# A change to a kernel

A Trainium2 kernel in Tile. Each change is traced through the code before it is run; then its result is given, and at the end why.

## The inputs

From the reference program:

~~~python
D_MODEL = 1024
BATCH = 1
SEQ = 512
DEPTH = 2
HEAD_DIM = 64
N_BRANCH = 4
BRANCH_WIDTH = D_MODEL // N_BRANCH
POOL_WINDOWS = (2, 4, 8, 16)
N_POOL_GROUPS = len(POOL_WINDOWS)
POOL_GROUP = BRANCH_WIDTH // N_POOL_GROUPS
CONV_K = 3
MOBA_HEADS = BRANCH_WIDTH // HEAD_DIM
MOBA_BLOCK = 256
MOBA_TOPK = 3
MOBA_Q_CHUNK = 64
FOX_HEADS = BRANCH_WIDTH // HEAD_DIM
FOX_Q_BLOCK = 128
D_FF = 4 * D_MODEL
ROPE_THETA = 500000.0
ROPE_DIM = HEAD_DIM // 4
ALPHA = (2 * DEPTH) ** 0.25
BETA = (8 * DEPTH) ** -0.25
LN_EPS = 1e-5
FORGET_BIAS_INIT = 2.0
IN_SPLIT_WIDTHS = (BRANCH_WIDTH,) * 10 + (FOX_HEADS, N_BRANCH * D_MODEL)
IN_WIDTH = 10 * BRANCH_WIDTH + FOX_HEADS + N_BRANCH * D_MODEL
FORGET_COL0 = 10 * BRANCH_WIDTH
kernel_name = "hybrid_parallel_pool_conv_moba_fox_block"
_drawn_inputs = setup_inputs
def setup_inputs(seed: int = 0) -> dict:
    key = jax.random.key(seed)
    ks = jax.random.split(key, 24)
    f32 = jnp.float32
    nrm = lambda k, shape, s: jax.random.normal(k, shape, f32) * s
    x = jax.random.normal(ks[0], (BATCH, SEQ, D_MODEL), f32)
    c = jax.random.normal(ks[1], (BATCH, D_MODEL), f32)
    offsets = jax.random.randint(ks[2], (BATCH, 1), 0, 1024, dtype=jnp.int32)
    positions = jnp.arange(SEQ, dtype=jnp.int32)[None, :] + offsets
    w_ada = nrm(ks[3], (DEPTH, D_MODEL, 6 * D_MODEL), D_MODEL ** -0.5)
    b_ada = nrm(ks[4], (DEPTH, 6 * D_MODEL), 0.01)
    w_in = nrm(ks[5], (DEPTH, D_MODEL, IN_WIDTH), D_MODEL ** -0.5)
    b_in_raw = nrm(ks[6], (DEPTH, IN_WIDTH), 0.01)
    forget_b = FORGET_BIAS_INIT + nrm(ks[7], (DEPTH, FOX_HEADS), 0.1)
    b_in = jnp.concatenate([b_in_raw[:, :FORGET_COL0], forget_b,
                            b_in_raw[:, FORGET_COL0 + FOX_HEADS:]], axis=-1)
    w_pool = nrm(ks[8], (DEPTH, N_POOL_GROUPS, POOL_GROUP, POOL_GROUP), POOL_GROUP ** -0.5)
    pool_scale = 1.0 + nrm(ks[9], (DEPTH, BRANCH_WIDTH), 0.02)
    conv_w = nrm(ks[10], (DEPTH, CONV_K, BRANCH_WIDTH), CONV_K ** -0.5)
    w_branch = nrm(ks[11], (DEPTH, N_BRANCH, BRANCH_WIDTH, D_MODEL), BRANCH_WIDTH ** -0.5)
    w_o = nrm(ks[12], (DEPTH, D_MODEL, D_MODEL), BETA * D_MODEL ** -0.5)
    ln1_g = 1.0 + nrm(ks[13], (DEPTH, D_MODEL), 0.02)
    ln1_b = nrm(ks[14], (DEPTH, D_MODEL), 0.02)
    w_up = nrm(ks[15], (DEPTH, D_MODEL, D_FF), D_MODEL ** -0.5)
    b_up = nrm(ks[16], (DEPTH, D_FF), 0.01)
    w_down = nrm(ks[17], (DEPTH, D_FF, D_MODEL), BETA * D_FF ** -0.5)
    ln2_g = 1.0 + nrm(ks[18], (DEPTH, D_MODEL), 0.02)
    ln2_b = nrm(ks[19], (DEPTH, D_MODEL), 0.02)
    return {"x": x, "c": c, "positions": positions, "w_ada": w_ada, "b_ada": b_ada,
            "w_in": w_in, "b_in": b_in, "w_pool": w_pool, "pool_scale": pool_scale,
            "conv_w": conv_w, "w_branch": w_branch, "w_o": w_o, "ln1_g": ln1_g, "ln1_b": ln1_b,
            "w_up": w_up, "b_up": b_up, "w_down": w_down, "ln2_g": ln2_g, "ln2_b": ln2_b}
def setup_inputs(seed=0):
    import zlib
    import numpy as np
    out = dict(_drawn_inputs(seed))
    spreads = {}
    factors = {'b_ada': 3.251, 'pool_scale': 22.263, 'b_up': 8.0}
    for name, (base, spread) in spreads.items():
        noise = np.random.default_rng([zlib.crc32(name.encode()), seed]).standard_normal(out[name].shape)
        drawn = base * np.exp(spread * noise) if base else spread * noise
        out[name] = __import__('jax').numpy.asarray(drawn.astype(out[name].dtype))
    for name, factor in factors.items():
        out[name] = (out[name] * factor).astype(out[name].dtype)
    return out
~~~

## The kernel

This version passes the check below.

~~~python
from contextlib import ExitStack
import concourse.bass as bass
import concourse.tile as tile
from concourse import mybir
from concourse._compat import with_exitstack
F32 = mybir.dt.float32
F32R = mybir.dt.float32r
BF16 = mybir.dt.bfloat16
I32 = mybir.dt.int32
AF = mybir.ActivationFunctionType
ALU = mybir.AluOpType
AX = mybir.AxisListType
PSUM = bass.MemoryType.PSUM
P = 128
D = 1024
T = 512
NT = T // P
KD = D // P
DEPTH = 2
FF = 4096
ALPHA = (2 * DEPTH) ** 0.25
EPS = 1e-5
C_MASK, C_TRI, C_ROT, C_IDENT, C_ICNT, C_IW, C_INV = 0, 128, 256, 384, 512, 544, 546
NCONST = 547
UNITS = 23
RAW_BUFS = 2
WHL_BUFS = 4
WHB_BUFS = 3
AW_BUFS = 2
T2_BUFS = 5
NH = 4
MOD_ACT = 2
O_OUTER = 4
D_OUTER = 28
@with_exitstack
def decoder_kernel(ctx, tc, x, c, positions, w_ada, b_ada, w_in, b_in, w_pool, pool_scale, conv_w,
                   w_branch, w_o, ln1_g, ln1_b, w_up, b_up, w_down, ln2_g, ln2_b, consts, out):
    nc = tc.nc
    V, S, G, TE = nc.vector, nc.scalar, nc.gpsimd, nc.tensor
    cp = ctx.enter_context(tc.tile_pool(name="cp", bufs=1))
    up = ctx.enter_context(tc.tile_pool(name="up", bufs=UNITS))
    wp = ctx.enter_context(tc.tile_pool(name="wp", bufs=1))
    tp = ctx.enter_context(tc.tile_pool(name="tp", bufs=T2_BUFS))
    sp = ctx.enter_context(tc.tile_pool(name="sp", bufs=6))
    pp = ctx.enter_context(tc.tile_pool(name="pp", bufs=1, space=PSUM))
    cnt = [0]
    def nm(s):
        cnt[0] += 1
        return f"{s}_{cnt[0]}"
    def unit(shape=(P, 1024), dt=F32):
        return up.tile(list(shape), dt, tag="unit", name=nm("unit"))
    def t2(n=512, dt=F32):
        return tp.tile([P, n], dt, tag="t2", name=nm("t2"))
    def small(n=1, tag="s1"):
        return sp.tile([P, n], F32, tag=tag, name=nm("s"))
    PB = {"mm": 3, "br": 1, "S": 2, "tr": 2}
    def bank(tag):
        return pp.tile([P, 512], F32, tag=tag, name=nm("ps_" + tag), bufs=PB[tag])
    def rd(ap):
        return ap.bitcast(F32)
    def split(hi, lo, src):
        S.copy(hi, src)
        V.tensor_tensor(lo, src, rd(hi), op=ALU.subtract)
    def mm3(ps, wh, wl, ah, al, first, last):
        TE.matmul(ps, wh, ah, start=first, stop=False)
        TE.matmul(ps, wh, al, start=False, stop=False)
        TE.matmul(ps, wl, ah, start=False, stop=last)
    def load(dst, src):
        ins = nc.sync.dma_start(dst, src)
        if ordered[0]:
            tc.keep_in_program_order(ins)
            ordered[1] = ins.ins.name
        else:
            tc.add_manual_dep(ins.ins, ordered[1], mybir.DependencyInfo(
                mybir.DependencyClass.NoSync, mybir.DependencyReason.DATA), reason="after the start")
        return ins
    ordered = [True, None]
    later = []
    def flush_stores():
        while later:
            load(*later.pop(0))
    c8 = cp.tile([KD, P], F32, name="c8")
    cst = cp.tile([P, NCONST], F32, name="cst")
    S.dma_start(c8, c[0].rearrange("(r p) -> r p", p=P))
    S.dma_start(cst, consts)
    xs = [unit() for _ in range(NT)]
    for i in range(NT):
        load(xs[i], x[0, i * P:(i + 1) * P, :])
    ident = cst[:, C_IDENT:C_IDENT + P]
    mhalf = cp.tile([P, 1], F32, name="mhalf")
    G.memset(mhalf, -0.5)
    uT = wp.tile([P, KD, 2, T], F32R, name="uT")
    HALF = [slice(0, 512), slice(512, 1024)]
    scol, ccol = cp.tile([P, KD], F32, name="scol"), cp.tile([P, KD], F32, name="ccol")
    ps = bank("tr")
    TE.transpose(ps[:, :KD], c8, ident[:KD, :KD])
    V.tensor_copy(ccol, ps[:, :KD])
    S.activation(scol, ccol, AF.Tanh, scale=0.5)
    V.tensor_scalar(scol, scol, 1.0, 0.5, op0=ALU.add, op1=ALU.mult)
    V.tensor_tensor(scol, scol, ccol, op=ALU.mult)
    def mean_rstd(xt, sums):
        nmean, rstd = small(), small()
        if len(sums) == 2:
            V.tensor_scalar(nmean, sums[0], sums[1], -1.0 / D, op0=ALU.add, op1=ALU.mult)
        else:
            V.tensor_scalar(nmean, sums[0], -1.0 / D, None, op0=ALU.mult)
        S.activation(t2(1024, BF16), xt, AF.Square, bias=nmean, accum_out=rstd)
        return nmean, rstd
    def finish_rstd(rstd):
        V.tensor_scalar(rstd, rstd, 1.0 / D, EPS, op0=ALU.mult, op1=ALU.add)
        G.tensor_tensor(rstd, rstd, mhalf, op=ALU.pow)
    for i, xt in enumerate(xs):
        sums = small()
        if i % 2 == 0:
            V.tensor_scalar(t2(1024, BF16), xt, 1.0, 0.0, op0=ALU.mult, op1=ALU.add, accum_out=sums)
        else:
            S.activation(t2(1024, BF16), xt, AF.Copy, accum_out=sums)
        nmean, rstd = mean_rstd(xt, [sums])
        finish_rstd(rstd)
        V.tensor_tensor(nmean, nmean, rstd, op=ALU.mult)
        if i % 2 == 0:
            V.tensor_scalar(xt, xt, rstd, nmean, op0=ALU.mult, op1=ALU.add)
        else:
            S.activation(xt, xt, AF.Identity, bias=nmean, scale=rstd)
    identb = cp.tile([P, P], BF16, name="identb")
    maskb = cp.tile([P, P], BF16, name="maskb")
    tri = cp.tile([P, P], F32R, name="tri")
    rot = cp.tile([P, P], F32R, name="rot")
    ones = cp.tile([P, P], F32R, name="ones")
    V.tensor_scalar(ones, ident, 0.0, 1.0, op0=ALU.mult, op1=ALU.add)
    V.tensor_copy(identb, ident)
    V.tensor_copy(maskb, cst[:, C_MASK:C_MASK + P])
    V.tensor_copy(tri, cst[:, C_TRI:C_TRI + P])
    V.tensor_copy(rot, cst[:, C_ROT:C_ROT + P])
    B_IN, B_GATE, B_UP, B_CONV, B_PS, B_ADA = 0, 18, 50, 82, 88, 90
    ADA_ROW = {0: B_ADA, 1: B_ADA + 8, 3: B_ADA + 16, 4: B_ADA + 24}
    cols, hgate, qbias, stage = [], [], [], []
    def bias_rows(l):
        st = unit()[:, 0:P]
        stage.append(st)
        G.memset(st, 0.0)
        def rows(dst, src, n):
            load(st[dst:dst + n, :], src.rearrange("(r p) -> r p", p=P))
        rows(B_ADA, b_ada[l, 0:2 * D], 16)
        rows(B_ADA + 16, b_ada[l, 3 * D:5 * D], 16)
        rows(B_IN, b_in[l, 0:2304], 18)
        rows(B_GATE, b_in[l, 2564:6660], 32)
        rows(B_UP, b_up[l], 32)
        load(st[B_CONV:B_CONV + 6, :], conv_w[l].rearrange("k (t p) -> (k t) p", p=P))
        rows(B_PS, pool_scale[l], 2)
    def bias_columns(l):
        st = stage[l]
        ps = bank("tr")
        TE.transpose(ps[:, :P], st, ident)
        cl = cp.tile([P, P], F32, name=f"cols{l}")
        V.tensor_copy(cl, ps[:, :P])
        for ch in (1, 4):
            a = cl[:, ADA_ROW[ch]:ADA_ROW[ch] + KD]
            V.tensor_scalar(a, a, 1.0, None, op0=ALU.add)
        cols.append(cl)
        hg = cp.tile([P, 32], F32, name=f"hgate{l}")
        V.tensor_scalar(hg, cl[:, B_GATE:B_GATE + 32], 0.5, None, op0=ALU.mult)
        hgate.append(hg)
        qb = cp.tile([P, 18], F32, name=f"qb{l}")
        V.tensor_scalar(qb, cl[:, 0:18], 0.125, None, op0=ALU.mult)
        qbias.append(qb)
    dp = ctx.enter_context(tc.tile_pool(name="dp", bufs=1, space=bass.MemoryType.DRAM))
    xmid = dp.tile([2, T, D], F32, name="xmid")
    csd = dp.tile([P, 2, T], F32, name="csd")
    def rotary_tables():
        cossin = unit((P, 2, T))
        COS, SIN = cossin[:, 0], cossin[:, 1]
        posi = t2(dt=I32)
        S.dma_start(posi, positions.broadcast_to([P, T]))
        ang, kk = t2(), t2()
        V.tensor_copy(ang, posi)
        V.tensor_scalar(ang, ang, cst[:, C_INV:C_INV + 1], None, op0=ALU.mult)
        MAGIC = 12582912.0
        V.tensor_scalar(kk, ang, 0.15915494309189535, MAGIC, op0=ALU.mult, op1=ALU.add)
        V.tensor_scalar(kk, kk, MAGIC, None, op0=ALU.subtract)
        for part in (6.28125, 0.0019350051879882812, 3.0199159819812327e-07):
            V.scalar_tensor_tensor(ang, kk, -part, ang, op0=ALU.mult, op1=ALU.add)
        V.tensor_scalar(ang, ang, 3.1415925, -3.1415925, op0=ALU.min, op1=ALU.max)
        S.activation(SIN, ang, AF.Sin)
        S.activation(kk, ang, AF.Sin, scale=0.5)
        V.tensor_tensor(kk, kk, kk, op=ALU.mult)
        V.tensor_scalar(COS, kk, -2.0, 1.0, op0=ALU.mult, op1=ALU.add)
        S.dma_start(csd, cossin)
        return COS, SIN
    adac = [[None] * 6 for _ in range(DEPTH)]
    gate_row = [[None] * 6 for _ in range(DEPTH)]
    def ada_cols(l, ch, t0, hl, n, ps, c0):
        for t in range(n):
            for a in range(2):
                TE.matmul(ps[:, c0 + 2 * t:c0 + 2 * t + 2], hl[:, a, t * P:(t + 1) * P], ones[:, 0:2],
                          start=(a == 0), stop=(a == 1))
        b = cols[l][:, ADA_ROW[ch] + t0:ADA_ROW[ch] + t0 + n]
        V.tensor_tensor(adac[l][ch][:, t0:t0 + n], ps[:, c0:c0 + 2 * n].rearrange("p (t a) -> p t a", a=2)[:, :, 0], b,
                        op=ALU.add)
    def ada_chunk(l, ch):
        acc = unit()
        gate = ch in (2, 5)
        if gate:
            G.memset(acc, 0.0)
            load(acc[0:1, :], b_ada[l:l + 1, ch * D:(ch + 1) * D])
        for h in range(2):
            for k in range(KD):
                aw = wp.tile([P, 512], F32, tag="aw", name=nm("aw"), bufs=AW_BUFS)
                c0 = ch * D + h * 512
                load(aw, w_ada[l, k * P:(k + 1) * P, c0:c0 + 512])
                a = acc[:, h * 512:h * 512 + 512]
                if k == 0 and not gate:
                    V.tensor_scalar(a, aw, scol[:, 0:1], None, op0=ALU.mult)
                else:
                    V.scalar_tensor_tensor(a, aw, scol[:, k:k + 1], a, op0=ALU.mult, op1=ALU.add)
                yield
        hl = [unit((P, 2, 512), F32R) for _ in range(2)]
        for h in range(2):
            split(hl[h][:, 0], hl[h][:, 1], acc[:, h * 512:h * 512 + 512])
        if gate:
            row = unit()
            for h in range(2):
                ps = bank("br")
                TE.matmul(ps, ones, hl[h][:, 0], start=True, stop=False)
                TE.matmul(ps, ones, hl[h][:, 1], start=False, stop=True)
                S.copy(row[:, h * 512:h * 512 + 512], ps)
            gate_row[l][ch] = row
        else:
            ps = bank("br")
            adac[l][ch] = cp.tile([P, KD], F32, name=f"ada{l}_{ch}")
            for h in range(2):
                ada_cols(l, ch, 4 * h, hl[h], 4, ps, 8 * h)
    pending = []
    def ada_step(n=1):
        for _ in range(n):
            while pending:
                try:
                    next(pending[0])
                    break
                except StopIteration:
                    pending.pop(0)
    def ada_flush():
        while pending:
            ada_step()
    def norm_tail(xt, grow, gb, bb, ps):
        sums = [small(), small()]
        for h in range(2):
            cs = HALF[h]
            V.tensor_tensor(ps[h], ps[h], grow[:, cs], op=ALU.mult)
            V.scalar_tensor_tensor(xt[:, cs], xt[:, cs], ALPHA, ps[h], op0=ALU.mult, op1=ALU.add,
                                   accum_out=sums[h])
        nmean, rstd = mean_rstd(xt, sums)
        t = unit()
        V.scalar_tensor_tensor(t, xt, nmean, gb, op0=ALU.add, op1=ALU.mult)
        finish_rstd(rstd)
        sums = [small(), small()]
        for h in range(2):
            cs = HALF[h]
            V.scalar_tensor_tensor(xt[:, cs], t[:, cs], rstd, bb[:, cs], op0=ALU.mult, op1=ALU.add,
                                   accum_out=sums[h])
        return sums
    def modulate(l, sc, sh, xt, sums, i):
        nmean, rstd = mean_rstd(xt, sums)
        finish_rstd(rstd)
        V.tensor_tensor(nmean, nmean, rstd, op=ALU.mult)
        xn = unit()
        for h in range(2):
            if h == 0:
                S.activation(xn[:, HALF[h]], xt[:, HALF[h]], AF.Identity, bias=nmean, scale=rstd)
            else:
                V.tensor_scalar(xn[:, HALF[h]], xt[:, HALF[h]], rstd, nmean, op0=ALU.mult, op1=ALU.add)
            ps = bank("tr")
            for j in range(4):
                k = 4 * h + j
                TE.transpose(ps[:, j * P:(j + 1) * P], xn[:, k * P:(k + 1) * P], ident)
            for j in range(4):
                k = 4 * h + j
                src, dst = ps[:, j * P:(j + 1) * P], xn[:, k * P:(k + 1) * P]
                b, a = adac[l][sh][:, k:k + 1], adac[l][sc][:, k:k + 1]
                if j % MOD_ACT != 1:
                    S.activation(dst, src, AF.Identity, bias=b, scale=a)
                else:
                    V.tensor_scalar(dst, src, a, b, op0=ALU.mult, op1=ALU.add)
            v = xn[:, HALF[h]].rearrange("p (k t) -> p k t", t=P)
            split(uT[:, 4 * h:4 * h + 4, 0, i * P:(i + 1) * P], uT[:, 4 * h:4 * h + 4, 1, i * P:(i + 1) * P], v)
    def load_raw(shape, parts, tag="raw"):
        raw = wp.tile([P] + list(shape), F32, tag=tag, name=nm(tag), bufs=RAW_BUFS)
        for dst, src in parts:
            last_load[0] = load(dst(raw), src)
        return raw
    last_load = [None]
    def whl(shape):
        return wp.tile([P] + list(shape), F32R, tag="whl", name=nm("whl"), bufs=WHL_BUFS)
    def kcols(w, c0, n):
        return w[:, c0:c0 + n].rearrange("(k p) m -> p k m", p=P)
    def col_weights(w, c0, n=256):
        raw = load_raw((KD, n), [(lambda r: r, kcols(w, c0, n))])
        for j in range(n // P):
            t = whl((2, KD, P))
            split(t[:, 0], t[:, 1], raw[:, :, j * P:(j + 1) * P])
            yield t
    def project(w, tiles, evac, nh):
        heads = []
        for ci, c0 in enumerate(tiles):
            for j, t in enumerate(col_weights(w, c0)):
                idx = 2 * ci + j
                if idx < nh:
                    ps = bank("mm" if idx < PB["mm"] else "br")
                    for k in range(KD):
                        mm3(ps[:, 0:256], t[:, 0, k], t[:, 1, k], uT[:, k, 0, 0:256], uT[:, k, 1, 0:256],
                            k == 0, k == KD - 1)
                    heads.append((idx, ps, t))
                    if len(heads) == nh:
                        for i2, p2, tt in heads:
                            for k in range(KD):
                                mm3(p2[:, 256:512], tt[:, 0, k], tt[:, 1, k], uT[:, k, 0, 256:512],
                                    uT[:, k, 1, 256:512], k == 0, k == KD - 1)
                            evac(i2, p2)
                else:
                    ps = bank("mm")
                    for k in range(KD):
                        mm3(ps, t[:, 0, k], t[:, 1, k], uT[:, k, 0], uT[:, k, 1], k == 0, k == KD - 1)
                    evac(idx, ps)
                if idx >= nh + 1:
                    flush_stores()
                ada_step(ada_rate[0])
    ada_rate = [2]
    def evac_split(dst, ps, bias):
        S.activation(dst[:, 0], ps, AF.Identity, bias=bias)
        V.scalar_tensor_tensor(dst[:, 1], ps, bias, rd(dst[:, 0]), op0=ALU.add, op1=ALU.subtract)
    def token_values(l, c0, n):
        w = w_in[l]
        vb = sp.tile([P, 260], F32, tag="vb", name=nm("vb"), bufs=2)
        load(vb[:, :n], b_in[l:l + 1, c0:c0 + n].broadcast_to([P, n]))
        raw = load_raw((KD, n), [(lambda r: r, kcols(w, c0, n))])
        th, tl = whl((KD, n)), whl((KD, n))
        split(th, tl, raw)
        vh, vl = unit((P, NT, 256), F32R), unit((P, NT, 256), F32R)
        z = None
        if n > 256:
            z = small(16, "z")
        for i in range(NT):
            ps = bank("mm")
            cs = slice(i * P, (i + 1) * P)
            for k in range(KD):
                mm3(ps[:, :n], uT[:, k, 0, cs], uT[:, k, 1, cs], th[:, k], tl[:, k], k == 0, k == KD - 1)
            vt = t2()
            V.tensor_tensor(vt[:, :n], ps[:, :n], vb[:, :n], op=ALU.add)
            split(vh[:, i], vl[:, i], vt[:, 0:256])
            if z is not None:
                V.tensor_copy(z[:, 4 * i:4 * i + 4], vt[:, 256:260])
        return vh, vl, z
    def attention(qs, ks, vh, vl, bias):
        ys = []
        for pr in range(2):
            y = unit((P, 2, T), F32R)
            ys.append(y)
            for hh in range(2):
                h = 2 * pr + hh
                hp = slice(64 * hh, 64 * hh + 64)
                vs = slice(P * pr, P * pr + P)
                pta = unit((P, 2, 2, 256), F32R)
                ptb = [unit((P, 4, 256), F32R) for _ in range(2)]
                pts = [[pta[:, a], ptb[a]] for a in range(2)]
                for a in range(2):
                    G.memset(rd(pts[a][0][:, 1, 0:P]), 0.0)
                    G.memset(rd(pts[a][1][:, 3, 0:P]), 0.0)
                for i in range(NT):
                    nv = P * (i + 1)
                    n = max(256, nv)
                    qc = slice(i * P, (i + 1) * P)
                    sps = bank("S")
                    TE.matmul(sps[:, :n], qs[pr][hp, 0, qc], ks[pr][hp, 0, :n], start=True, stop=False)
                    TE.matmul(sps[:, qc], identb, maskb, start=False, stop=False)
                    if bias is not None:
                        hb = slice(32 * h, 32 * h + 32)
                        TE.matmul(sps[:, :n], bias[0][hb, qc], bias[1][hb, :n], start=False, stop=False,
                                  tile_position=(32 * h, 0))
                    TE.matmul(sps[:, :n], qs[pr][hp, 0, qc], ks[pr][hp, 1, :n], start=False, stop=False)
                    TE.matmul(sps[:, :n], qs[pr][hp, 1, qc], ks[pr][hp, 0, :n], start=False, stop=True)
                    mx, sm = small(), small()
                    V.reduce_max(mx, sps[:, :nv], axis=AX.X, negate=True)
                    pr_ = t2()
                    S.activation(pr_[:, :nv], sps[:, :nv], AF.Exp, bias=mx, accum_out=sm)
                    V.reciprocal(sm, sm)
                    V.tensor_scalar(pr_[:, :nv], pr_[:, :nv], sm, None, op0=ALU.mult)
                    tps = bank("tr")
                    for j in range(i + 1):
                        TE.transpose(tps[:, j * P:(j + 1) * P], pr_[:, j * P:(j + 1) * P], ident)
                    oc = slice((i % 2) * P, (i % 2) * P + P)
                    src = tps[:, :nv].rearrange("p (j q) -> p j q", q=P)
                    split(pts[0][i // 2][:, 0:i + 1, oc], pts[1][i // 2][:, 0:i + 1, oc], src)
                av = bank("mm")
                for half in range(2):
                    nj = 2 * half + 2
                    oc = slice(256 * half, 256 * half + 256)
                    for j in range(nj):
                        mm3(av[:, oc], vh[:, j, vs], vl[:, j, vs], pts[0][half][:, j], pts[1][half][:, j],
                            j == 0, j == nj - 1)
                split(y[hp, 0], y[hp, 1], av[hp, :])
        return ys
    def forget_rows(z):
        mn, e, s, s2, acc = (small(16, "lf") for _ in range(5))
        V.tensor_scalar(mn, z, 0.0, None, op0=ALU.min)
        S.activation(e, z, AF.Abs)
        S.activation(e, e, AF.Exp, scale=-1.0)
        V.tensor_scalar(s, e, 2.0, None, op0=ALU.add)
        V.reciprocal(s, s)
        V.tensor_tensor(s, s, e, op=ALU.mult)
        V.tensor_tensor(s2, s, s, op=ALU.mult)
        V.tensor_scalar(acc, s2, 1.0 / 15, None, op0=ALU.mult)
        for q in (13, 11, 9, 7, 5, 3):
            V.scalar_tensor_tensor(acc, acc, 1.0 / q, s2, op0=ALU.add, op1=ALU.mult)
        V.scalar_tensor_tensor(acc, acc, 1.0, s, op0=ALU.add, op1=ALU.mult)
        V.scalar_tensor_tensor(acc, acc, -2.0, mn, op0=ALU.mult, op1=ALU.add)
        lh = sp.tile([P, 16], F32R, tag="lh", name=nm("lh"), bufs=2)
        ll = sp.tile([P, 16], F32R, tag="lh", name=nm("ll"), bufs=2)
        V.tensor_copy(lh, acc)
        V.tensor_tensor(ll, acc, rd(lh), op=ALU.subtract)
        ps = bank("br")
        for i in range(NT):
            for j in range(i + 1):
                for a, lx in enumerate((lh, ll)):
                    TE.matmul(ps[:, 4 * i:4 * i + 4], tri if j == i else ones, lx[:, 4 * j:4 * j + 4],
                              start=(j == 0 and a == 0), stop=(j == i and a == 1))
        cum = small(16, "lf")
        V.tensor_copy(cum, ps[:, 0:16])
        ch = sp.tile([P, 16], F32R, tag="lh", name=nm("ch"), bufs=2)
        V.tensor_copy(ch, cum)
        c4 = cum.rearrange("p (i h) -> p i h", h=4)
        h4 = rd(ch).rearrange("p (i h) -> p i h", h=4)
        stg = unit((P, 2, NT, 4, 32))
        stq, stk = stg[:, 0], stg[:, 1]
        G.memset(stg, 0.0)
        G.memset(stq[:, :, :, 2:4], 1.0)
        G.memset(stk[:, :, :, 0:2], 1.0)
        V.tensor_copy(stq[:, :, :, 0], h4)
        V.tensor_tensor(stq[:, :, :, 1], c4, h4, op=ALU.subtract)
        V.tensor_scalar(stk[:, :, :, 2], stq[:, :, :, 0], -1.0, None, op0=ALU.mult)
        V.tensor_scalar(stk[:, :, :, 3], stq[:, :, :, 1], -1.0, None, op0=ALU.mult)
        res = unit((P, 2, T), F32R)
        for a in range(2):
            ps = bank("tr")
            for i in range(NT):
                TE.transpose(ps[:, i * P:(i + 1) * P], stg[:, a, i].rearrange("p h c -> p (h c)"), ident)
            S.copy(res[:, a], ps)
        return res[:, 0], res[:, 1]
    def bcast(row):
        b = unit()
        load(b, row.broadcast_to([P, 1024]))
        return b
    def out_project(w, nk, n_outer, act, finish, g_row, b_row, xsrc):
        accs = []
        for tags in (("tr", "tr"), ("S", "S"), ("mm", "mm"), ("mm", "br")):
            accs.append([bank(t) for t in tags])
        def block(k, i, ah, al, wh, wl):
            cs = slice(i * P, (i + 1) * P)
            for h in range(2):
                ns = slice(h * 512, h * 512 + 512)
                mm3(accs[i][h], ah[:, cs], al[:, cs], wh[:, ns], wl[:, ns], k == 0, k == nk - 1)
        held = []
        raw = None
        rows = []
        for k in range(nk):
            if k % 2 == 0:
                raw = load_raw((2, 1024), [(lambda r: r, w[k * P:(k + 2) * P, :].rearrange("(a p) m -> p a m", p=P))])
            if k < n_outer:
                t = whl((2, 1024))
                wh, wl = t[:, 0], t[:, 1]
            else:
                wh, wl = unit(dt=F32R), unit(dt=F32R)
            split(wh, wl, raw[:, k % 2])
            ah, al = act(k)
            if k < n_outer:
                for i in range(NT):
                    block(k, i, ah, al, wh, wl)
            else:
                held.append((k, ah, al, wh, wl))
            if k == nk - 2:
                with tc.issue_after(last_load[0].ins):
                    rows += [bcast(g_row), bcast(b_row)]
                    xts = [unit() for _ in range(NT)]
                    for i in range(NT):
                        load(xts[i], xsrc[i * P:(i + 1) * P, :])
        for i in range(NT):
            for k, ah, al, wh, wl in held:
                block(k, i, ah, al, wh, wl)
            finish(i, xts[i], rows, accs[i])
    def first_projection(w, tiles, evac):
        n = 2 * len(tiles)
        banks = [bank(t) for t in ("mm", "mm", "mm", "br", "S", "S")[:n]]
        adac[0][0], adac[0][1] = cp.tile([P, KD], F32, name="ada0_0"), cp.tile([P, KD], F32, name="ada0_1")
        wts = [None] * KD
        def loads(k):
            aw = [unit((P, 4, 2, P)) for _ in range(2)]
            for a in range(2):
                for q in range(2):
                    load(aw[a][:, :, q], kcols(w_ada[0, 512 * a:512 * a + 512], q * D + k * P, P))
            raw = unit((P, n // 2, 256))
            a = 0
            while a < n // 2:
                b = a + 1
                while b < n // 2 and tiles[b] == tiles[b - 1] + 256:
                    b += 1
                load(raw[:, a:b].rearrange("p a m -> p (a m)"),
                                  w[k * P:(k + 1) * P, tiles[a]:tiles[b - 1] + 256])
                a = b
            return aw, raw
        def prepare(k, aw, raw):
            acc = unit()[:, 0:256]
            for kk in range(KD):
                src = aw[kk // 4][:, kk % 4].rearrange("p q m -> p (q m)")
                if kk == 0:
                    V.tensor_scalar(acc, src, scol[:, 0:1], None, op0=ALU.mult)
                else:
                    V.scalar_tensor_tensor(acc, src, scol[:, kk:kk + 1], acc, op0=ALU.mult, op1=ALU.add)
            hl = t2(512, F32R).rearrange("p (a m) -> p a m", a=2)
            split(hl[:, 0], hl[:, 1], acc)
            ps = bank("tr")
            for q in range(2):
                ada_cols(0, q, k, hl[:, :, q * P:(q + 1) * P], 1, ps, 2 * q)
            ps = bank("tr")
            for i in range(NT):
                TE.transpose(ps[:, i * P:(i + 1) * P], xs[i][:, k * P:(k + 1) * P], ident)
            v = t2()
            S.activation(v, ps, AF.Identity, bias=adac[0][0][:, k:k + 1], scale=adac[0][1][:, k:k + 1])
            split(uT[:, k, 0], uT[:, k, 1], v)
            wts[k] = whl((2, n // 2, 256))
            split(wts[k][:, 0], wts[k][:, 1], raw)
        def products(k):
            for m in range(n):
                ms = slice((m % 2) * P, (m % 2) * P + P)
                mm3(banks[m], wts[k][:, 0, m // 2, ms], wts[k][:, 1, m // 2, ms], uT[:, k, 0], uT[:, k, 1],
                    k == 0, k == KD - 1)
        loaded = [loads(0)]
        bias_rows(0)
        loaded.append(loads(1))
        bias_columns(0)
        for k in range(KD):
            prepare(k, *loaded[k])
            if k + 2 < KD:
                loaded.append(loads(k + 2))
            if k:
                products(k - 1)
        products(KD - 1)
        for m in range(n):
            evac(m, banks[m])
    for l in range(DEPTH):
        pending += [ada_chunk(l, ch) for ch in (2, 3, 4)]
        qk = [None] * 4
        def rotary_evac(idx, ps):
            scale = 0.125 if idx < 2 else 1.0
            b = (qbias[l] if idx < 2 else cols[l])[:, 8 + idx:9 + idx]
            qf = t2()
            S.activation(qf, ps, AF.Identity, bias=b, scale=scale)
            tmp = unit((P, 2, T), F32R)
            split(tmp[:, 0], tmp[:, 1], qf)
            rp = bank("S")
            TE.matmul(rp, rot, tmp[:, 0], start=True, stop=False)
            TE.matmul(rp, rot, tmp[:, 1], start=False, stop=True)
            a = t2()
            V.tensor_tensor(a, rp, SIN, op=ALU.mult)
            V.tensor_tensor(qf, qf, COS, op=ALU.mult)
            V.tensor_tensor(qf, qf, a, op=ALU.add)
            q = unit((P, 2, T), F32R)
            split(q[:, 0], q[:, 1], qf)
            qk[idx] = q
        if l == 0:
            COS, SIN = None, None
        else:
            cossin = unit((P, 2, T))
            COS, SIN = cossin[:, 0], cossin[:, 1]
            load(cossin, csd)
        if l == 0:
            COS, SIN = rotary_tables()
            first_projection(w_in[l], [1024, 1280], rotary_evac)
            ordered[0] = False
            bias_rows(1)
            bias_columns(1)
        else:
            project(w_in[l], [1024, 1280], rotary_evac, NH)
        vh, vl, _ = token_values(l, 1536, 256)
        y_moba = attention(qk[0:2], qk[2:4], vh, vl, None)
        cl = cols[l]
        y_pool = [None, None]
        def pool_evac(idx, ps):
            pe = t2(528)
            G.memset(pe[:, 0:16], 0.0)
            pv = pe[:, 16:528]
            S.activation(pv, ps, AF.Identity, bias=cl[:, idx:idx + 1])
            cur, w = pe, 1
            sums = {}
            for lvl in range(4 if idx else 2):
                nxt = t2(528)
                if lvl < 3:
                    G.memset(nxt[:, 0:16], 0.0)
                V.tensor_tensor(nxt[:, 16:528], cur[:, 16:528], cur[:, 16 - w:528 - w], op=ALU.add)
                cur, w = nxt, 2 * w
                sums[w] = nxt
            pooled = t2()
            for g in range(2):
                hp = slice(64 * g, 64 * g + 64)
                s = sums[(2, 4, 8, 16)[2 * idx + g]]
                V.scalar_tensor_tensor(pooled[hp, :], s[hp, 16:528], cst[hp, C_IW + idx:C_IW + idx + 1],
                                       pe[hp, 16:528], op0=ALU.mult, op1=ALU.subtract)
                V.tensor_tensor(pooled[hp, 0:16], s[hp, 16:32],
                                cst[hp, C_ICNT + 16 * idx:C_ICNT + 16 * idx + 16], op=ALU.mult)
                V.tensor_tensor(pooled[hp, 0:16], pooled[hp, 0:16], pe[hp, 16:32], op=ALU.subtract)
            ph = unit((P, 2, T), F32R)
            split(ph[:, 0], ph[:, 1], pooled)
            wr = t2()[:, 0:P]
            G.memset(wr, 0.0)
            for g in range(2):
                hp = slice(64 * g, 64 * g + 64)
                load(wr[hp, hp], w_pool[l, 2 * idx + g])
            wh = t2(2 * P, F32R).rearrange("p (a m) -> p a m", a=2)
            split(wh[:, 0], wh[:, 1], wr)
            yp = bank("S")
            mm3(yp, wh[:, 0], wh[:, 1], ph[:, 0], ph[:, 1], True, True)
            y = unit((P, 2, T), F32R)
            sc = cl[:, B_PS + idx:B_PS + idx + 1]
            S.activation(y[:, 0], yp, AF.Identity, scale=sc)
            V.scalar_tensor_tensor(y[:, 1], yp, sc, rd(y[:, 0]), op0=ALU.mult, op1=ALU.subtract)
            y_pool[idx] = y
        project(w_in[l], [0], pool_evac, 0)
        y_conv = [None, None]
        cc, zz = [None, None], [None, None]
        def conv_evac(idx, ps):
            kind, t = idx // 2, idx % 2
            if kind == 0:
                cc[t] = t2()
                S.activation(cc[t], ps, AF.Identity, bias=cl[:, 4 + t:5 + t])
            elif kind == 1:
                v = t2(528)
                G.memset(v[:, 14:16], 0.0)
                V.scalar_tensor_tensor(v[:, 16:528], ps, cl[:, 6 + t:7 + t], cc[t], op0=ALU.add, op1=ALU.mult)
                z = t2()
                wc = [cl[:, B_CONV + 2 * j + t:B_CONV + 2 * j + t + 1] for j in range(3)]
                V.tensor_scalar(z, v[:, 16:528], wc[2], None, op0=ALU.mult)
                V.scalar_tensor_tensor(z, v[:, 15:527], wc[1], z, op0=ALU.mult, op1=ALU.add)
                V.scalar_tensor_tensor(z, v[:, 14:526], wc[0], z, op0=ALU.mult, op1=ALU.add)
                zz[t] = z
            else:
                yf = t2()
                V.scalar_tensor_tensor(yf, ps, cl[:, 2 + t:3 + t], zz[t], op0=ALU.add, op1=ALU.mult)
                y = unit((P, 2, T), F32R)
                split(y[:, 0], y[:, 1], yf)
                y_conv[t] = y
        project(w_in[l], [512, 768, 256], conv_evac, 0)
        merged = [unit((P, 2, T)) for _ in range(4)]
        mhl = [None] * KD
        def gates(n, ys):
            for dp in range(4):
                raw = load_raw((KD, 256), [(lambda r: r, kcols(w_in[l], 2564 + n * D + dp * 256, 256))])
                rawb = load_raw((2, 256), [(lambda r: r, w_branch[l, n, :, dp * 256:dp * 256 + 256]
                                            .rearrange("(k p) m -> p k m", p=P))], "rawb")
                for j in range(2):
                    d = 2 * dp + j
                    t = whl((2, KD, P))
                    split(t[:, 0], t[:, 1], raw[:, :, j * P:(j + 1) * P])
                    tb = wp.tile([P, 2, 2, P], F32R, tag="whb", name=nm("whb"), bufs=WHB_BUFS)
                    split(tb[:, 0], tb[:, 1], rawb[:, :, j * P:(j + 1) * P])
                    ps = bank("mm")
                    for k in range(KD):
                        mm3(ps, t[:, 0, k], t[:, 1, k], uT[:, k, 0], uT[:, k, 1], k == 0, k == KD - 1)
                    tg = t2()
                    S.activation(tg, ps, AF.Tanh, bias=hgate[l][:, n * KD + d:n * KD + d + 1], scale=0.5)
                    bp = bank("br")
                    for k in range(2):
                        mm3(bp, tb[:, 0, k], tb[:, 1, k], ys[k][:, 0], ys[k][:, 1], k == 0, k == 1)
                    m = merged[dp][:, j]
                    if n == 0:
                        V.scalar_tensor_tensor(m, tg, 1.0, bp, op0=ALU.add, op1=ALU.mult)
                    else:
                        V.scalar_tensor_tensor(tg, tg, 1.0, bp, op0=ALU.add, op1=ALU.mult)
                        V.tensor_tensor(m, m, tg, op=ALU.add)
                    if n == 3:
                        hl = unit((P, 2, T), F32R)
                        S.activation(hl[:, 0], m, AF.Identity, scale=0.5)
                        V.scalar_tensor_tensor(hl[:, 1], m, 0.5, rd(hl[:, 0]), op0=ALU.mult, op1=ALU.subtract)
                        mhl[d] = hl
                    ada_step(ada_rate[0])
        gates(0, y_pool)
        fqk = [None] * 4
        def fox_evac(idx, ps):
            q = unit((P, 2, T), F32R)
            if idx < 2:
                qf = t2()
                S.activation(qf, ps, AF.Identity, bias=qbias[l][:, 14 + idx:15 + idx], scale=0.125)
                split(q[:, 0], q[:, 1], qf)
            else:
                evac_split(q, ps, cl[:, 14 + idx:15 + idx])
            fqk[idx] = q
        vh, vl, z = token_values(l, 2304, 260)
        cqk = forget_rows(z)
        project(w_in[l], [1792, 2048], fox_evac, 0)
        y_fox = attention(fqk[0:2], fqk[2:4], vh, vl, cqk)
        gates(1, y_conv)
        gates(2, y_moba)
        gates(3, y_fox)
        ada_flush()
        pending += [ada_chunk(l, 5)] + ([ada_chunk(l + 1, 0), ada_chunk(l + 1, 1)] if l + 1 < DEPTH else [])
        def finish1(i, xt, rows, ps):
            st = norm_tail(xt, gate_row[l][2], *rows, ps)
            later.append((xmid[0, i * P:(i + 1) * P, :], xt))
            modulate(l, 4, 3, xt, st, i)
        out_project(w_o[l], KD, O_OUTER, lambda k: (mhl[k][:, 0], mhl[k][:, 1]), finish1,
                    ln1_g[l:l + 1, :], ln1_b[l:l + 1, :], x[0] if l == 0 else xmid[1])
        hts = [unit((P, 2, T)) for _ in range(FF // P // 2)]
        def up_evac(idx, ps):
            r = t2()
            S.activation(r, ps, AF.Relu, bias=cl[:, B_UP + idx:B_UP + idx + 1])
            S.activation(hts[idx // 2][:, idx % 2], r, AF.Square)
        project(w_up[l], list(range(0, FF, 256)), up_evac, NH)
        ada_flush()
        def h_hl(k):
            t = unit((P, 2, T), F32R)
            split(t[:, 0], t[:, 1], hts[k // 2][:, k % 2])
            return t[:, 0], t[:, 1]
        def finish2(i, xt, rows, ps):
            last = l + 1 == DEPTH
            st = norm_tail(xt, gate_row[l][5], *rows, ps)
            later.append(((out[0] if last else xmid[1])[i * P:(i + 1) * P, :], xt))
            if last:
                flush_stores()
            if not last:
                modulate(l + 1, 1, 0, xt, st, i)
        out_project(w_down[l], FF // P, D_OUTER, h_hl, finish2,
                    ln2_g[l:l + 1, :], ln2_b[l:l + 1, :], xmid[0])
_INS = ["x", "c", "positions", "w_ada", "b_ada", "w_in", "b_in", "w_pool", "pool_scale", "conv_w",
        "w_branch", "w_o", "ln1_g", "ln1_b", "w_up", "b_up", "w_down", "ln2_g", "ln2_b"]
def _constants():
    import numpy as np
    p = np.arange(P)
    cst = np.zeros((P, NCONST), np.float32)
    cst[:, C_MASK:C_MASK + P] = np.where(p[None, :] > p[:, None], -1e38, 0.0)
    cst[:, C_TRI:C_TRI + P] = p[:, None] <= p[None, :]
    d = p % 64
    for m in range(P):
        if d[m] < 8:
            cst[m + 8, C_ROT + m] = -1.0
        elif d[m] < 16:
            cst[m - 8, C_ROT + m] = 1.0
    cst[:, C_IDENT:C_IDENT + P] = np.eye(P)
    t = np.arange(16)
    for idx in range(2):
        for g in range(2):
            w = (2, 4, 8, 16)[2 * idx + g]
            rows = slice(64 * g, 64 * g + 64)
            cst[rows, C_ICNT + 16 * idx:C_ICNT + 16 * idx + 16] = 1.0 / np.minimum(t + 1, w)
            cst[rows, C_IW + idx] = 1.0 / w
    inv = (500000.0 ** (-np.arange(0, 16, 2) / 16.0)).astype(np.float32)
    cst[:, C_INV] = np.where(d < 16, inv[d % 8], 0.0)
    return cst
def kernel(**inputs):
    import numpy as np
    import concourse.bacc as bacc
    from concourse.bass_utils import run_bass_kernel_spmd
    nc = bacc.Bacc("TRN2", target_bir_lowering=False, num_devices=1)
    arrays, args = {}, []
    for name in _INS:
        a = np.ascontiguousarray(inputs[name])
        arrays[f"in_{name}_dram"] = a
        args.append(nc.dram_tensor(f"in_{name}_dram", a.shape, mybir.dt.from_np(a.dtype), kind="ExternalInput").ap())
    cst = _constants()
    arrays["in_consts_dram"] = cst
    args.append(nc.dram_tensor("in_consts_dram", cst.shape, F32, kind="ExternalInput").ap())
    args.append(nc.dram_tensor("out_0_dram", (1, T, D), F32, kind="ExternalOutput").ap())
    with tile.TileContext(nc) as tc:
        decoder_kernel(tc, *args)
    r = run_bass_kernel_spmd(nc, [arrays], core_ids=[0])
    return r.results[0]["out_0_dram"]
~~~

## The check

Each version is built for the chip and then run in the instruction-level simulator with its race detector on. The run must end, and the outputs must be finite and agree with the reference within bounds. A version can fail by a data race, a semaphore race, a deadlock, NaN or inf, wrong values, a read of memory that it has not written, or a refusal by the build. The simulator fills memory that was never written with NaN and refuses most reads of bytes that still belong to an earlier tile. Tile gives a tile its slot at its first write; tiles of one tag take their slots in the order in which the code first writes them, while other ready work may be reordered; a deadlock over slots is found when the kernel is built.

## Change 1, to the kernel above

~~~diff
--- before.py
+++ after.py
@@ -138,7 +138,6 @@
     def bias_rows(l):
         st = unit()[:, 0:P]
         stage.append(st)
-        G.memset(st, 0.0)
         def rows(dst, src, n):
             load(st[dst:dst + n, :], src.rearrange("(r p) -> r p", p=P))
         rows(B_ADA, b_ada[l, 0:2 * D], 16)
@@ -151,9 +150,10 @@
     def bias_columns(l):
         st = stage[l]
         ps = bank("tr")
-        TE.transpose(ps[:, :P], st, ident)
-        cl = cp.tile([P, P], F32, name=f"cols{l}")
-        V.tensor_copy(cl, ps[:, :P])
+        n = B_ADA + 32
+        TE.transpose(ps[:, :n], st[:n], ident[:n, :n])
+        cl = cp.tile([P, n], F32, name=f"cols{l}")
+        V.tensor_copy(cl, ps[:, :n])
         for ch in (1, 4):
             a = cl[:, ADA_ROW[ch]:ADA_ROW[ch] + KD]
             V.tensor_scalar(a, a, 1.0, None, op0=ALU.add)
@@ -491,11 +491,14 @@
         banks = [bank(t) for t in ("mm", "mm", "mm", "br", "S", "S")[:n]]
         adac[0][0], adac[0][1] = cp.tile([P, KD], F32, name="ada0_0"), cp.tile([P, KD], F32, name="ada0_1")
         wts = [None] * KD
-        def loads(k):
-            aw = [unit((P, 4, 2, P)) for _ in range(2)]
-            for a in range(2):
+        def load_ada(k0, g):
+            kp = 4 // g
+            aw = [unit((P, kp, 2, g * P)) for _ in range(2 * g)]
+            for a, t in enumerate(aw):
                 for q in range(2):
-                    load(aw[a][:, :, q], kcols(w_ada[0, 512 * a:512 * a + 512], q * D + k * P, P))
+                    load(t[:, :, q], kcols(w_ada[0, kp * P * a:kp * P * (a + 1)], q * D + k0 * P, g * P))
+            return aw
+        def load_rows(k):
             raw = unit((P, n // 2, 256))
             a = 0
             while a < n // 2:
@@ -503,22 +506,24 @@
                 while b < n // 2 and tiles[b] == tiles[b - 1] + 256:
                     b += 1
                 load(raw[:, a:b].rearrange("p a m -> p (a m)"),
-                                  w[k * P:(k + 1) * P, tiles[a]:tiles[b - 1] + 256])
+                     w[k * P:(k + 1) * P, tiles[a]:tiles[b - 1] + 256])
                 a = b
-            return aw, raw
-        def prepare(k, aw, raw):
-            acc = unit()[:, 0:256]
+            return raw
+        def ada_first(k0, g, aw):
+            kp = 4 // g
+            acc = unit()[:, 0:2 * g * P]
             for kk in range(KD):
-                src = aw[kk // 4][:, kk % 4].rearrange("p q m -> p (q m)")
+                src = aw[kk // kp][:, kk % kp].rearrange("p q m -> p (q m)")
                 if kk == 0:
                     V.tensor_scalar(acc, src, scol[:, 0:1], None, op0=ALU.mult)
                 else:
                     V.scalar_tensor_tensor(acc, src, scol[:, kk:kk + 1], acc, op0=ALU.mult, op1=ALU.add)
-            hl = t2(512, F32R).rearrange("p (a m) -> p a m", a=2)
+            hl = unit((P, 2, 2 * g * P), F32R)
             split(hl[:, 0], hl[:, 1], acc)
             ps = bank("tr")
             for q in range(2):
-                ada_cols(0, q, k, hl[:, :, q * P:(q + 1) * P], 1, ps, 2 * q)
+                ada_cols(0, q, k0, hl[:, :, q * g * P:(q + 1) * g * P], g, ps, 2 * g * q)
+        def prepare(k, raw):
             ps = bank("tr")
             for i in range(NT):
                 TE.transpose(ps[:, i * P:(i + 1) * P], xs[i][:, k * P:(k + 1) * P], ident)
@@ -532,16 +537,21 @@
                 ms = slice((m % 2) * P, (m % 2) * P + P)
                 mm3(banks[m], wts[k][:, 0, m // 2, ms], wts[k][:, 1, m // 2, ms], uT[:, k, 0], uT[:, k, 1],
                     k == 0, k == KD - 1)
-        loaded = [loads(0)]
-        bias_rows(0)
-        loaded.append(loads(1))
-        bias_columns(0)
-        for k in range(KD):
-            prepare(k, *loaded[k])
-            if k + 2 < KD:
-                loaded.append(loads(k + 2))
-            if k:
-                products(k - 1)
+        groups = [(0, 1), (1, 1), (2, 2), (4, 2), (6, 2)]
+        raws, aws = [None] * KD, []
+        for gi, (k0, g) in enumerate(groups):
+            aws.append(load_ada(k0, g))
+            for k in range(k0, k0 + g):
+                raws[k] = load_rows(k)
+            if gi == 0:
+                bias_rows(0)
+                bias_columns(0)
+        for gi, (k0, g) in enumerate(groups):
+            ada_first(k0, g, aws[gi])
+            for k in range(k0, k0 + g):
+                prepare(k, raws[k])
+                if k:
+                    products(k - 1)
         products(KD - 1)
         for m in range(n):
             evac(m, banks[m])
~~~

### Trace

1. Hunks, in order.
   - `bias_rows`: `G.memset(st, 0.0)` is removed. The tile is `st`, tag "unit", written only by DMAs.
   - `bias_columns`: the transpose, `cl` and its copy shrink to `n = B_ADA + 32` = 122 rows and columns (PSUM tag "tr", pool cp).
   - `loads` is divided into `load_ada(k0, g)`, with `2 * g` unit tiles of shape (P, 4/g, 2, g*128), and `load_rows(k)`, with one unit tile.
   - `prepare` is divided into `ada_first(k0, g, aw)` and `prepare(k, raw)`. The `hl` tile moves from tag "t2" to tag "unit", and `ada_cols` gets n = g and `c0 = 2 * g * q`.
   - The driver now has groups (0,1),(1,1),(2,2),(4,2),(6,2). A first loop traces all loads, and a second traces all compute.

2. Removed memset: does the transpose still read an unwritten row of `st`? The DMAs write rows 0-17 (`B_IN`), 18-49 (`B_GATE`), 50-81 (`B_UP`), 82-87 (conv), 88-89 (`B_PS`), 90-105 and 106-121 (`B_ADA`). That is every row 0..121, each 128 columns wide. `TE.transpose(ps[:, :n], st[:n], ident[:n, :n])` reads rows 0..121 only. The highest column used of `cl` is `ADA_ROW[4] + 7` = 90+24+7 = 121, inside 122. `bias_rows(1)` has the same coverage. The line `st[:n]` closes this.

3. Shapes in `load_ada`. For g = 1, kp = 4: 2 tiles of 4·2·128 = 1024 floats. For g = 2, kp = 2: 4 tiles of 2·2·256 = 1024 floats. The source for tile a is rows `kp*P*a` to `kp*P*(a+1)`: a = 3 with kp = 2 gives rows 768..1023, which is in bounds. Columns at q = 1, k0 = 6, g = 2 run from 1024+768 to 2048, also in bounds. `t[:, :, q]` is (128, kp, g·128), the same as `kcols`. Reading `aw[kk // kp][:, kk % kp]` at kk = 0, 5, 7 with kp = 2 gives tile 0 row 0, tile 2 row 1 and tile 3 row 1, so the k indices match.

4. `ada_first` arithmetic. `acc` has 2·g·128 columns: 256 or 512. `hl` at g = 2 is (P, 2, 512), 1024 elements, which fits the 4 KiB slot. `hl[:, :, q*g*P:(q+1)*g*P]` with n = g indexes `t*P` for t = 0, 1, correctly. PSUM columns for g = 2 are 0..3 for q = 0 and 4..7 for q = 1, which are disjoint. The bias slice `ADA_ROW[q] + k0` with width g fits the destination `adac[0][q][:, k0:k0+g]`. `cols[0]` is appended by `bias_columns(0)` in the first loop, before any `ada_first`. Values agree with the earlier version.

5. PSUM tag "tr" (2 banks) is first used by `c8`, then `bias_columns`, then per group one bank for `ada_cols` and one per `prepare`. Each is drained by a copy or `split` before later reuse. `products(k-1)` uses the accumulating banks mm×3 and br, one per m, so no two of its accumulation groups share a bank.

6. Slots of tag "unit": does the first loop fit in `UNITS = 23`? First writes in code order, counting each:
   - `xs[0..3]`: 1-4.
   - `cossin` in `rotary_tables()`, called before `first_projection`: 5.
   - Group 0: two `aw` 6-7, `raw0` 8; then `st` 9.
   - Group 1: two `aw` 10-11, `raw1` 12.
   - Group 2: four `aw` 13-16, `raw2`, `raw3` 17-18.
   - Group 3: four `aw` 19-22, `raw4`, `raw5` 23-24.
   - Group 4: four `aw` 25-28, `raw6`, `raw7` 29-30.

   Only then does the second loop write `acc` of group 0 (31st) and its `hl` (32nd). Thirty tiles are written by loads before the first `acc`, against 23 slots. Seven releases are needed for the loads, and an eighth for `acc`.

7. Which of these tiles can be released before `acc` number 31 gets a slot?
   - `xs`: read by the transposes of every `prepare(k)`, up to k = 7, so all four are held. They are normalised in place, which does not free them.
   - `cossin`: `rotary_evac` reads `COS` and `SIN` only after `products(KD - 1)`, so it is held.
   - `aw` (16 tiles): their only readers are the `V.tensor_scalar(acc, src, ...)` and `V.scalar_tensor_tensor(acc, src, ...)` lines, which write `acc`. None can run before `acc` has a slot, and `acc` is behind all 30 tiles in tag order. All 16 are held.
   - `st`: read by the transpose in `bias_columns(0)`, which needs no unit tile. One release.
   - `raw`: read by `split(wts[k][:, 0], wts[k][:, 1], raw)`. This needs no `acc`, only a "whl" tile, so it may be reordered ahead of `acc`.

8. How many `raw` tiles can be freed that way? `WHL_BUFS = 4`, and no "whl" tile was written before this function. So `wts[0]` to `wts[3]` can take slots and free `raw0` to `raw3`. `wts[4]` needs `wts[0]` released by `products(0)`, which reads `uT[:, 0]`. `uT` is written from `v`, which needs `adac[0][0]` and `adac[0][1]`; those come from `ada_cols` of group 0 and so from `acc`. So four at most.

9. Best case in total: 1 + 4 = 5 releases, against 7 for the loads alone. By hand: slot 23 goes to `raw4`; `raw5` (24th) takes the slot of `st`; the four `aw` of group 4 (25-28) take those of `raw0` to `raw3`. `raw6` (29th) then finds nothing. It waits for an `aw`, whose readers wait for `acc`, which comes after `raw6` and `raw7` in tag order. The cycle closes with no freedom left. With fewer early splits it stops sooner, at the same kind of point.

10. Could the order relax, with `acc` taking a slot before `raw6`? Tiles of one tag are first written in code order, and the loads stand in the first loop, ahead of every `ada_first`. In the earlier driver `loads(k + 2)` followed `prepare(k, ...)`, so `acc` of step 0 came after only 4+1+3+1+3 = 12 tiles. That interleaving was the thing that kept the tag within 23, and the new driver drops it.

11. Remaining places. Moving `hl` to "unit" eases "t2" (5 buffers) and adds to the tag already over its count. The DMA chain in `load` keeps program order among loads and adds no release. No unwritten read or race shows in the printed lines.

12. Weighing: the row coverage, shapes and column offsets all close. The slot demand of tag "unit" does not: at least 25 tiles must be live together before the first `acc` can be placed, and 23 slots exist. This holds on every schedule and is met while the kernel is scheduled, before any value is computed. The forecast is a deadlock over slots, found at the build.

Verdict before the run: it deadlocks (chance of passing: 3 in 100).

### Result

The version deadlocked.

~~~text
DeadlockException: Deadlock detected!
Tile whl_86_441 (needed by I-442, InstTensorCopy from kernel.py::62) is waiting for a slot of tag 'whl' of pool 'wp' (bufs=4); all of that tag's slots are held by whl_65_292, whl_71_323, whl_77_370, whl_80_394.
Tile unit_58_260 (needed by I-261, InstDMACopy from kernel.py::69) is waiting for a slot of tag 'unit' of pool 'up' (bufs=23); all of that tag's slots are held by unit_1_77, unit_26_158, unit_2_78, unit_34_182, unit_35_183, unit_39_208, unit_3_79, unit_40_209, unit_42_216, unit_43_217, unit_44_218, unit_45_219, unit_48_232, unit_49_233, unit_4_80, unit_50_234, unit_51_235, unit_52_244, unit_53_246, unit_54_248, unit_55_249, unit_56_250, unit_57_251.
If the tiles on a line above must be live at the same time, raise bufs= for their tag or give some of them another tag.
  line 779, in kernel: with tile.TileContext(nc) as tc:
~~~

## Trying a fix

Step 9 found this fault: `unit_58_260` is its `raw6`. The 23 holders are `xs`, `cossin`, 16 `aw`, `raw4` and `raw5`. The `whl` line is step 8's limit: `whl_86_441` is `wts[4]`, behind `wts[0]` to `wts[3]`. Each `ada_first` must precede distant loads.

~~~diff
--- before.py
+++ after.py
@@ -540,11 +540,12 @@
         groups = [(0, 1), (1, 1), (2, 2), (4, 2), (6, 2)]
         raws, aws = [None] * KD, []
-        for gi, (k0, g) in enumerate(groups):
+        def load_group(k0, g):
             aws.append(load_ada(k0, g))
             for k in range(k0, k0 + g):
                 raws[k] = load_rows(k)
-            if gi == 0:
-                bias_rows(0)
-                bias_columns(0)
+        load_group(*groups[0])
+        bias_rows(0)
+        bias_columns(0)
+        load_group(*groups[1])
         for gi, (k0, g) in enumerate(groups):
             ada_first(k0, g, aws[gi])
@@ -553,4 +554,6 @@
                 if k:
                     products(k - 1)
+            if gi + 2 < len(groups):
+                load_group(*groups[gi + 2])
         products(KD - 1)
         for m in range(n):
~~~

At most two groups are loaded before the older one is computed. The peak in code order is `xs` 4, `cossin` 1, two groups 12, `acc` and `hl` 2: 19 of 23 slots. `wts` needs two of four "whl" slots, since `products(k - 1)` follows `prepare(k)`. No tile or byte is added. What remains is a second fault in the 122-row transpose or the widened columns, both of which close by hand, so a pass is likely. Chance of passing: 92 in 100.

The patched version passed the check.

The pass shows that the tag fits its 23 slots; it does not measure the peak of 19, and the patched version was not run on a chip. The patch cures the fault; it keeps the wider loads and gives up tracing groups 2 to 4 ahead of all compute. The call could also stand directly after `ada_first`: there the live tiles are at most 5 + 2 + 6 + 6 = 19, by a count made by hand; that placing was not run. The row coverage and wider columns passed only together with the rest.

## Why change 1 failed

The rule that decides the case comes from the check's statement: tiles of one tag are first written in the order in which the code writes them. So `acc` cannot take a "unit" slot ahead of a load that the code places before it. Before the change, `loads(k + 2)` stood after `prepare(k, *loaded[k])`, so in code order `acc` of step k and its last reads came before the tiles of `loads(k + 2)`.

On a chip. The build stops while the instructions are being ordered, so no program exists and nothing reaches a chip.

The trace in hindsight. The forecast was right, and by the real cause. Steps 6 to 9 decided it, down to the tile that waits and the full "whl" slots.

Two details are false. The first, in step 6: "Thirty tiles are written by loads". `cossin` is written by `S.activation(SIN, ...)` and the `V.tensor_scalar(COS, ...)` line, so loads write 29; the slot sum is unaffected. The second, in step 5: "Each is drained by a copy or `split`". The banks of `ada_cols` are drained by its `V.tensor_tensor` add and those of `prepare` by `S.activation(v, ps, ...)`; only the first two are drained by a copy. The banks are still drained before reuse, so the verdict does not change.

The result bears out step 10: `acc` was not placed ahead of `raw6`. The values behind the row coverage of step 2 and the shapes of steps 3 and 4 were not computed in the failing run; the patched version keeps those lines and passed.

To carry over. When a change hoists loads of a loop ahead of its compute, count, in code order, the tiles of each tag written before the first consumer's own tile in that tag. Subtract only those whose accesses can all finish before that consumer's tile has a slot, as `st` and, through the four "whl" slots, `raw0` to `raw3` could here. What is left, with the consumer's own tile, must not exceed `bufs`.
